# Buffer rotation for the first macro's outputs, and the completion handshake of the outputs moved jointly by Vector, Pool and Scalar

A Trainium2 kernel in Tile, reviewed for correctness before it was run.

## The reference

~~~python
import numpy as np
def setup_inputs():
    return {
        "x": np.random.randn(8192, 8192).astype(np.float32),
        "k": 1,
    }
def reference(x: np.ndarray, k: int) -> np.ndarray:
    return np.rot90(x, k)
import numpy as _np_drawn
_drawn = setup_inputs
def setup_inputs():
    _np_drawn.random.seed(146725708)
    return _drawn()
~~~

## The kernel before

This version passed the check below.

~~~python
import copy
import concourse.bass as bass
import concourse.tile as tile
from concourse import mybir
P = 128
R = 1024
T = R // P
W = 4096
G = 4
J = W // (G * P)
CH = G * P
F = G * R
SLOTS = T * J - 1
Q = 32
BY_DVE = 3
BY_POOL = 9
BY_PE = [0, 4]
EARLY = range(T + 2)
BOTH = EARLY[-4:]
END = T
H = 2
LAND = 2
OUTS = 3
LINE = 1024
TURN = [[1, 2, 0, 1, 0, 2, 1, 0], [2, 1, 0, 2, 0, 1, 2, 0]]
TIGHT = 4
HEAD = 224
def whole_reads(nc):
    for fn in nc.m.functions:
        for block in fn.blocks:
            for n, ins in enumerate(block.instructions):
                if not isinstance(ins, mybir.InstDMACopy):
                    continue
                src = ins.ins[0]
                ap = [list(d) for d in src.ap]
                if len(ap) == 3 and ap[2][0] == 1 and ap[1][0] == ap[2][1]:
                    ap = [ap[0], [1, 1], [1, ap[1][1] * ap[2][1]]]
                    block.instructions[n] = copy.replace(
                        ins,
                        ins=[copy.replace(src, ap=ap)],
                        ant_dge_precooked=False,
                    )
class Place:
    def __init__(self, out, top, rows, left, cols):
        self.out, self.top, self.rows, self.left, self.cols = out, top, rows, left, cols
    def at(self, shift):
        cols = bass.ds(self.left + shift, self.cols)
        return self.out[self.top : self.top + self.rows, cols].rearrange(
            "(g m) f -> m g f", m=P
        )
    def key(self):
        return (self.top, self.rows, self.cols)
def key_of(v):
    if isinstance(v, bass.AP):
        return (v.tensor.name, v.offset, str(list(v.ap)))
    if isinstance(v, Place):
        return v.key()
    return str(v)
class Op:
    def __init__(self, name, args, kwargs):
        self.name, self.args, self.kwargs, self.inc = name, args, kwargs, None
    def then_inc(self, sem, n=1):
        assert self.inc is None
        self.inc = (sem, n)
    def key(self):
        if self.name == "wait_ge":
            return (self.name, str(self.args[0]))
        named = sorted((k, key_of(v)) for k, v in self.kwargs.items())
        return (self.name, [key_of(v) for v in self.args], named, str(self.inc))
    def run(self, e, shift=0, value=None):
        if self.name == "wait_ge":
            e.wait_ge(self.args[0], self.args[1] if value is None else value)
            return
        kwargs = {k: v.at(shift) if isinstance(v, Place) else v for k, v in self.kwargs.items()}
        i = getattr(e, self.name)(*self.args, **kwargs)
        if self.inc:
            i.then_inc(*self.inc)
class Program:
    def __init__(self):
        self.parts, self.now = {}, None
    def part(self, kk):
        self.now = self.parts.setdefault(kk, [])
    def __getattr__(self, name):
        def record(*args, **kwargs):
            op = Op(name, args, kwargs)
            self.now.append(op)
            return op
        return record
    def play(self, nc, e, first=None, times=0):
        span = range(first, first + 2 * times) if times else range(0)
        for kk, ops in self.parts.items():
            if kk not in span:
                for op in ops:
                    op.run(e)
            elif kk == first:
                self.loop(nc, e, first, times)
    def loop(self, nc, e, first, times):
        turns = [
            [op for kk in (first + 2 * i, first + 2 * i + 1) for op in self.parts[kk]]
            for i in range(times)
        ]
        for i, ops in enumerate(turns):
            assert len(ops) == len(turns[0]), (str(e.engine), i, len(ops), len(turns[0]))
            for a, b in zip(ops, turns[0]):
                assert a.key() == b.key(), (str(e.engine), i, a.key(), b.key())
        with nc.Fori(1, times + 1, engines=[e.engine]) as i:
            passed = nc.alloc_semaphore("passed") if e is nc.gpsimd else None
            waited = False
            for ops in zip(*turns):
                op = ops[0]
                if waited and op.name != "wait_ge" and passed is not None:
                    e.sem_inc(passed, 1)
                waited = op.name == "wait_ge"
                if op.name == "wait_ge":
                    n = [o.args[1] for o in ops]
                    step = n[1] - n[0]
                    assert n == [n[0] + k * step for k in range(times)]
                    assert n[0] > 0 and step >= 0
                    op.run(e, value=i * step + (n[0] - step) if step else n[0])
                    continue
                left = [v.left for o in ops for v in o.kwargs.values() if isinstance(v, Place)]
                if left:
                    step = left[1] - left[0]
                    assert left == [left[0] + k * step for k in range(times)]
                    op.run(e, shift=i * step - step)
                else:
                    op.run(e)
def slot(kk, t, j):
    return t * J + j if kk % 2 == 0 else j * J + t
def kernel_body(tc: tile.TileContext, x: bass.AP, k: bass.AP, out: bass.AP):
    nc = tc.nc
    assert k == 1, f"only k=1 supported, got {k}"
    nc.at_finalize(whole_reads)
    N, M = x.shape
    dt = x.dtype
    macros = [(r0, c0) for r0 in range(0, N, R) for c0 in range(0, M, W)]
    KK = len(macros)
    n_out = KK * J
    n_load = KK * T
    assert T == J
    outs = [(kk, range(T), [j]) for kk in range(KK - 1) for j in range(J)]
    wide = T // END
    for t in range(0, T, END):
        outs.append((KK - 1, range(t, t + END), range(wide)))
    outs += [(KK - 1, range(T), [j]) for j in range(wide, J)]
    assert len(outs) == n_out
    outs = [(*o, [(j, g * P) for j in reversed(o[2]) for g in range(G)]) for o in outs]
    def by_pe(kk):
        if kk in (0, KK - 1):
            return list(range(J))
        return BY_PE if kk < KK - 2 else [*range(0, J, 2), J - 1]
    def in_quadrants(kk, j):
        return j not in by_pe(kk)
    moved = [in_quadrants(kk, js[0]) for kk, _, js, _ in outs]
    FIRST = [n_out - J, n_out - J + 1]
    parts, evicted, seen = {}, {}, 0
    for n, (kk, ts, js, blocks) in enumerate(outs):
        if moved[n]:
            continue
        rows = len(ts) * P
        end = len(blocks) * rows
        ends = [F // H, F - CH, F] if kk < KK - 1 else [F // H, end]
        if kk < KK - 1 and js[0] == J - 1:
            ends = [F // H, F // H + rows, F]
        spans = [range(lo, hi, P) for lo, hi in zip([0, *ends], ends)]
        halves = [(i + (kk == KK - 1)) % H for i in range(len(spans))]
        order = [seen + i for i in range(len(spans))]
        if n in FIRST:
            tiles = [range(T // 2), range(T // 2, T)]
            if n == FIRST[0]:
                tiles = [range(T // 2), range(T // 2, T - 1), [T - 1]]
            spans = [[g * rows + t * P for g in range(G) for t in few] for few in tiles]
            halves = [1, 0, 0][: len(spans)]
            order = [seen, seen + 1, seen + 3] if n == FIRST[0] else [seen - 1, seen + 1]
        elif kk < KK - 1 and js[0] == 0:
            tiles = [range(T // 2), range(T // 2, T - 1), [T - 1]]
            spans = [[g * rows + t * P for g in range(G) for t in few] for few in tiles]
        parts[n] = []
        for span, h, k in zip(spans, halves, order):
            cols = [
                f
                for f in span
                if kk == KK - 1 or js[0] < J - 1 or ts[f % rows // P] < T - 1
            ]
            parts[n].append((k, h, tuple(cols)))
            evicted[k] = seen
            seen += 1
    def moved_until(n):
        return sum(moved[: n + 1])
    def turned_until(n):
        return sum(len(parts[i]) for i in range(n + 1) if i in parts)
    head = nc.alloc_sbuf_tensor("head", [P, HEAD], dt)
    ident, scratch = head[:, :P], head[:, P : P + 1]
    bufs = [nc.alloc_sbuf_tensor(f"buf{i}", [P, F], dt) for i in range(LAND + OUTS)]
    ring = nc.alloc_sbuf_tensor("ring", [P, SLOTS * CH], dt)
    for b in bufs:
        assert nc.lookup_mloc(b).addr % LINE == 0
    ps = [
        nc.alloc_psum_tensor(f"ps{h}", [P, F // H], mybir.dt.float32)
        for h in range(H)
    ]
    corner = ps[1][:, F // H - CH :]
    s_id = nc.alloc_semaphore("s_id")
    s_land = [nc.alloc_semaphore(f"s_land{i}") for i in range(LAND + OUTS)]
    s_store = [nc.alloc_semaphore(f"s_store{i}") for i in range(LAND + OUTS)]
    s_rev = nc.alloc_semaphore("s_rev")
    s_half = nc.alloc_semaphore("s_half")
    s_ev = nc.alloc_semaphore("s_ev")
    s_corner = nc.alloc_semaphore("s_corner")
    s_freed = nc.alloc_semaphore("s_freed")
    s_dve = nc.alloc_semaphore("s_dve")
    s_act = nc.alloc_semaphore("s_act")
    s_pool = nc.alloc_semaphore("s_pool")
    def load_buf(m):
        if m < T:
            return m % (LAND + OUTS)
        return LAND + 2 if m == T else (m - T - 1) % LAND
    def out_buf(n):
        e = n - (KK * J - J)
        if e < 0:
            return LAND + TURN[n // J % 2][n % J]
        ends = [load_buf(n_load - 2)]
        ends += [LAND + i for i in reversed(range(OUTS))]
        ends += [load_buf(n_load - 1)]
        return ends[e % len(ends)]
    def once(e):
        seen = {}
        def wait(sem, n):
            if seen.get(sem, 0) < n:
                seen[sem] = n
                e.wait_ge(sem, n)
        return wait
    def room_for(wait, n):
        b = out_buf(n)
        stores = [i for i in range(n) if out_buf(i) == b]
        loads = [i for i in range(n_load) if load_buf(i) == b]
        if stores:
            wait(s_store[b], 16 * len(stores))
        elif loads:
            taken(wait, loads[-1])
    def tight(n):
        return n < n_out - J and n % J == TIGHT
    def taken(wait, m):
        kk, t = divmod(m, T)
        wait(s_rev, max(rev[m, j] for j in range(J)))
        if t == T - 1 and kk < KK - 1:
            wait(s_corner, kk + 1)
    def strides(js, unit):
        for n in range(len(js), 0, -1):
            if len(js) % n:
                continue
            step = js[1] - js[0] if n > 1 else 1
            jump = js[n] - js[0] if n < len(js) else 0
            if js == [js[0] + i * jump + k * step for i in range(len(js) // n) for k in range(n)]:
                return [[jump * unit, len(js) // n]] * (n < len(js)) + [[step * unit, n]]
    def split(js):
        while js:
            n = max(n for n in range(1, len(js) + 1) if strides(js[:n], 1))
            yield js[:n]
            js = js[n:]
    pieces, rev = {}, {}
    done = 0
    for m in range(n_load):
        kk, t = divmod(m, T)
        here = by_pe(kk)
        rest = [j for j in range(J) if j not in here]
        if kk == KK - 1:
            got = [here] if t < T - 1 else [here[:wide], here[wide:-1], here[-1:]]
        elif t < T - 1:
            got = [here, rest]
        else:
            inner = [j for j in here if 0 < j < J - 1]
            got = [here[:1], [j for j in rest if j < J - 1], [J - 1], inner]
        got = [part for js in got for part in split(js)]
        pieces[m] = got
        for js in got:
            done += 1
            for j in js:
                rev[m, j] = done
    def at(v, first, dims):
        return bass.AP(
            tensor=v.tensor, offset=v[:, first : first + 1].offset, ap=[v.ap[0], *dims]
        )
    def landed(b, js):
        return at(bufs[b][:], (js[0] + 1) * CH - 1, [*strides(js, CH), [-1, CH]])
    def chunk(kk, t, js):
        if (kk, t, js[0]) == (KK - 1, T - 1, J - 1):
            return at(ring[:], 0, [[CH, 1], [1, CH]])
        places = [slot(kk, t, j) for j in js]
        assert max(places) < SLOTS
        return at(ring[:], places[0] * CH, [*strides(places, CH), [1, CH]])
    def moves(n, share):
        kk, ts, (j,), _ = outs[n]
        rows = len(ts) * P
        places = [slot(kk, t, j) for t in ts if (t, j) != (T - 1, J - 1)]
        ((step, tiles),) = strides(places, CH)
        for a, q in share:
            yield (
                at(
                    bufs[out_buf(n)][q * Q : q * Q + Q, :],
                    a * Q,
                    [[rows, G], [P, tiles], [1, Q]],
                ),
                at(
                    ring[a * Q : a * Q + Q, :],
                    places[0] * CH + q * Q,
                    [[P, G], [step, tiles], [1, Q]],
                ),
            )
    pairs = [(a, q) for a in range(P // Q) for q in range(P // Q)]
    def load(e, m, queue):
        r0, c0 = macros[m // T]
        b = load_buf(m)
        rows = slice(0, P)
        if m in BOTH:
            rows = slice(0 if queue is nc.sync else 1, P, 2)
        r = r0 + m % T * P
        e.dma_start(
            out=bufs[b][rows, :], in_=x[r : r + P, c0 : c0 + W][rows, :]
        ).then_inc(s_land[b], 16)
    def queues(m):
        if m in BOTH:
            return [nc.sync, nc.scalar]
        return [nc.scalar if m in EARLY and m % 2 else nc.sync]
    def load_in_turn(e, m, queue):
        if queue not in queues(m):
            return
        last = [i for i in range(m) if load_buf(i) == load_buf(m)]
        taken(e.wait_ge, last[-1])
        load(e, m, queue)
    def landings(m):
        return 16 * sum(1 + (i in BOTH) for i in range(m + 1) if load_buf(i) == load_buf(m))
    def turned_in(n):
        kk, _, (j,), _ = outs[n]
        return rev[kk * T + T - 1 - (j == J - 1), j]
    with tc.tile_critical():
        for m in range(LAND + OUTS):
            for e in queues(m):
                load(e, m, e)
    tc.close()
    tc.compile()
    def by_gpsimd(e):
        e.part(-1)
        e.memset(ident, 0.0).then_inc(s_id, 1)
        e.wait_ge(s_id, 1)
        e.affine_select(
            out=ident,
            in_=ident,
            compare_op=mybir.AluOpType.not_equal,
            fill=1.0,
            base=0,
            pattern=[[-1, P]],
            channel_multiplier=1,
        ).then_inc(s_id, 1)
        wait = once(e)
        for n, (kk, _, js, _) in enumerate(outs):
            e.part(kk)
            if moved[n]:
                room_for(wait, n)
                wait(s_rev, turned_in(n))
                for c, (to, of) in enumerate(moves(n, pairs[BY_DVE : BY_DVE + BY_POOL])):
                    if c == BY_POOL - 1:
                        wait(s_act, moved_until(n))
                        wait(s_dve, moved_until(n))
                    i = e.tensor_copy(out=to, in_=of)
                i.then_inc(s_pool, 1)
    def by_sync(e):
        for m in range(LAND + OUTS, n_load):
            load_in_turn(e, m, nc.sync)
    def by_vector(e):
        wait = once(e)
        for m in range(n_load):
            kk, t = divmod(m, T)
            e.part(kk)
            b = load_buf(m)
            n = m - T
            if n >= 0 and moved[n]:
                room_for(wait, n)
                wait(s_rev, turned_in(n))
                for to, of in moves(n, pairs[:BY_DVE]):
                    i = e.tensor_copy(out=to, in_=of)
                i.then_inc(s_dve, 1)
            e.wait_ge(s_land[b], landings(m))
            if n >= 0:
                if moved[n]:
                    e.wait_ge(s_pool, moved_until(n))
                else:
                    e.wait_ge(s_half, turned_until(n))
            for js in pieces[m]:
                if (m, js[0]) == (n_load - 1, J - 1):
                    e.wait_ge(s_half, turned_until(KK * J - J))
                if kk < KK - 1 and (t, js[0]) == (T - 1, J - 1):
                    wait(s_rev, rev[m, 0])
                    e.tensor_copy(
                        out=at(bufs[b][:], 0, [[CH, 1], [1, CH]]), in_=landed(b, js)
                    ).then_inc(s_rev, 1)
                    continue
                turn = e.transpose if in_quadrants(kk, js[0]) else e.tensor_copy
                turn(out=chunk(kk, t, js), in_=landed(b, js)).then_inc(s_rev, 1)
    def in_turn():
        for n in parts:
            if n == FIRST[0]:
                early, late = parts[n], parts[FIRST[1]]
                yield n, early[:2]
                yield FIRST[1], late[:1]
                yield n, early[2:]
                yield FIRST[1], late[1:]
            elif n != FIRST[1]:
                yield n, parts[n]
    def by_tensor(e):
        e.part(-1)
        wait = once(e)
        e.wait_ge(s_id, 2)
        used = {}
        for n, some in in_turn():
            kk, ts, js, blocks = outs[n]
            e.part(kk)
            rows = len(ts) * P
            order = [(part, f) for part in some for f in part[2]]
            if js[0] == 0 and kk < KK - 1:
                late = parts[n][-1]
                order.sort(key=lambda o: (o[0] == late, o[1] % rows, o[1]))
            last = dict(order)
            for part, f in order:
                _, h, cols = part
                j, off = blocks[f // rows]
                t = ts[f % rows // P]
                if kk < KK - 1 and js[0] == 0 and f == parts[n][-1][2][0]:
                    m = kk * T + T - 1
                    wait(s_rev, rev[m, J - 1])
                    wait(s_freed, kk)
                    for g in range(G):
                        i = e.transpose(
                            corner[:, g * P : g * P + P],
                            bufs[load_buf(m)][:, g * P : g * P + P],
                            ident,
                        )
                    i.then_inc(s_corner, 1)
                if n == KK * J - J and h:
                    wait(s_freed, KK - 1)
                if used.get(h, part) != part:
                    wait(s_ev, evicted[used[h][0]] + 1)
                wait(s_rev, rev[kk * T + t, j])
                if part == parts[n][0] and f == last[part] and n != FIRST[1] and not tight(n):
                    room_for(wait, n)
                to = cols.index(f) * P
                i = e.transpose(
                    ps[h][:, to : to + P],
                    chunk(kk, t, [j])[:, 0, off : off + P],
                    ident,
                )
                if f == last[part]:
                    i.then_inc(s_half, 1)
                    used[h] = part
    def by_scalar(e):
        e.part(-1)
        wait = once(e)
        e.wait_ge(s_id, 2)
        e.copy(scratch, ident[:, :1])
        for m in EARLY[LAND + OUTS :]:
            load_in_turn(e, m, nc.scalar)
        for n, (kk, ts, js, blocks) in enumerate(outs):
            e.part(kk)
            r0, c0 = macros[kk]
            rows = len(ts) * P
            b = out_buf(n)
            if moved[n] or tight(n) or n == FIRST[1] or (kk < KK - 1 and js[0] == J - 1):
                room_for(wait, n)
            todo = list(moves(n, pairs[BY_DVE + BY_POOL :])) if moved[n] else []
            for to, of in todo[:1]:
                e.copy(to, of)
            if kk < KK - 1 and js[0] == J - 1:
                e.wait_ge(s_corner, kk + 1)
                e.copy(
                    at(bufs[b][:], rows - P, [[rows, G], [1, P]]),
                    at(corner, 0, [[P, G], [1, P]]),
                ).then_inc(s_freed, 1)
            if moved[n]:
                for to, of in todo[1:]:
                    i = e.copy(to, of)
                i.then_inc(s_act, 1)
                e.wait_ge(s_pool, moved_until(n))
            else:
                for k, h, cols in parts[n]:
                    e.wait_ge(s_half, k + 1)
                    run, deep = len(cols) * P, 1
                    if cols[-1] - cols[0] >= run:
                        run = P * sum(f // rows == cols[0] // rows for f in cols)
                        deep = len(cols) * P // run
                    e.copy(
                        at(bufs[b][:], cols[0], [[rows, deep], [1, run]]),
                        at(ps[h][:], 0, [[run, deep], [1, run]]),
                    ).then_inc(s_ev, 1)
                e.wait_ge(s_ev, turned_until(n))
            groups = len(blocks)
            top = M - c0 - js[0] * CH - groups * P
            left = r0 + ts[0] * P
            e.dma_start(
                out=Place(out, top, groups * P, left, rows),
                in_=bufs[b][:, : groups * rows].rearrange("m (g f) -> m g f", f=rows),
            ).then_inc(s_store[b], 16)
    by_sync(nc.sync)
    for e, by, first, times in (
        (nc.gpsimd, by_gpsimd, 1, 6),
        (nc.vector, by_vector, 2, 6),
        (nc.tensor, by_tensor, 2, 6),
        (nc.scalar, by_scalar, None, 0),
    ):
        program = Program()
        by(program)
        program.play(nc, e, first, times)
    last = {out_buf(n): n for n in range(n_out)}
    for b in sorted(last, key=last.get):
        nc.sync.wait_ge(s_store[b], 16 * sum(out_buf(n) == b for n in range(n_out)))
_INS = ['x', 'k']
_OUTS = [((8192, 8192), 'float32')]
_NUMBERS = {'k': 1}
def kernel(**inputs):
    import numpy as _np
    import concourse.bacc as _bacc
    import concourse.tile as _tile
    from concourse import mybir as _mybir
    from concourse.bass_utils import run_bass_kernel_spmd as _run
    nc = _bacc.Bacc("TRN2", target_bir_lowering=False, num_devices=1)
    arrays, args = {}, []
    for name in _INS:
        if name in _NUMBERS:
            args.append(_NUMBERS[name])
            continue
        a = _np.ascontiguousarray(inputs[name])
        if a.dtype.kind in "iu":
            a = a.astype(_np.int64)
        arrays[f"in_{name}_dram"] = a
        args.append(nc.dram_tensor(f"in_{name}_dram", a.shape, _mybir.dt.from_np(a.dtype), kind="ExternalInput").ap())
    for i, (shape, dtype) in enumerate(_OUTS):
        dt = _mybir.dt.from_np(_np.dtype(dtype))
        args.append(nc.dram_tensor(f"out_{i}_dram", shape, dt, kind="ExternalOutput").ap())
    with _tile.TileContext(nc) as tc:
        kernel_body(tc, *args)
    r = _run(nc, [arrays], core_ids=[0])
    got = tuple(r.results[0][f"out_{i}_dram"] for i in range(len(_OUTS)))
    return got[0]
~~~

## The change

The change gives the first eight outputs their own buffer order, `START`, so that output 1 takes the landing buffer that frees early and output 4 no longer needs the late room check. It also drops `s_dve`. Pool no longer waits for Vector's share of a moved output. Scalar starts the store once Vector has finished the first reversal of tile `n + T`, which comes after Vector's own copies and after its wait on `s_pool`.

~~~diff
--- before.py
+++ after.py
@@ -21,8 +21,9 @@
 H = 2
 LAND = 2
 OUTS = 3
 LINE = 1024
+START = [1, 0, 2, 1, 0, 2, 1, 0]
 TURN = [[1, 2, 0, 1, 0, 2, 1, 0], [2, 1, 0, 2, 0, 1, 2, 0]]
 TIGHT = 4
 HEAD = 224
 def whole_reads(nc):
@@ -207,9 +208,8 @@
     s_half = nc.alloc_semaphore("s_half")
     s_ev = nc.alloc_semaphore("s_ev")
     s_corner = nc.alloc_semaphore("s_corner")
     s_freed = nc.alloc_semaphore("s_freed")
-    s_dve = nc.alloc_semaphore("s_dve")
     s_act = nc.alloc_semaphore("s_act")
     s_pool = nc.alloc_semaphore("s_pool")
     def load_buf(m):
         if m < T:
@@ -217,9 +217,9 @@
         return LAND + 2 if m == T else (m - T - 1) % LAND
     def out_buf(n):
         e = n - (KK * J - J)
         if e < 0:
-            return LAND + TURN[n // J % 2][n % J]
+            return LAND + (START if n < J else TURN[n // J % 2])[n % J]
         ends = [load_buf(n_load - 2)]
         ends += [LAND + i for i in reversed(range(OUTS))]
         ends += [load_buf(n_load - 1)]
         return ends[e % len(ends)]
@@ -238,9 +238,9 @@
             wait(s_store[b], 16 * len(stores))
         elif loads:
             taken(wait, loads[-1])
     def tight(n):
-        return n < n_out - J and n % J == TIGHT
+        return J <= n < n_out - J and n % J == TIGHT
     def taken(wait, m):
         kk, t = divmod(m, T)
         wait(s_rev, max(rev[m, j] for j in range(J)))
         if t == T - 1 and kk < KK - 1:
@@ -360,9 +360,8 @@
                 wait(s_rev, turned_in(n))
                 for c, (to, of) in enumerate(moves(n, pairs[BY_DVE : BY_DVE + BY_POOL])):
                     if c == BY_POOL - 1:
                         wait(s_act, moved_until(n))
-                        wait(s_dve, moved_until(n))
                     i = e.tensor_copy(out=to, in_=of)
                 i.then_inc(s_pool, 1)
     def by_sync(e):
         for m in range(LAND + OUTS, n_load):
@@ -377,10 +376,9 @@
             if n >= 0 and moved[n]:
                 room_for(wait, n)
                 wait(s_rev, turned_in(n))
                 for to, of in moves(n, pairs[:BY_DVE]):
-                    i = e.tensor_copy(out=to, in_=of)
-                i.then_inc(s_dve, 1)
+                    e.tensor_copy(out=to, in_=of)
             e.wait_ge(s_land[b], landings(m))
             if n >= 0:
                 if moved[n]:
                     e.wait_ge(s_pool, moved_until(n))
@@ -478,9 +476,9 @@
             if moved[n]:
                 for to, of in todo[1:]:
                     i = e.copy(to, of)
                 i.then_inc(s_act, 1)
-                e.wait_ge(s_pool, moved_until(n))
+                e.wait_ge(s_rev, rev[n + T, pieces[n + T][0][0]])
             else:
                 for k, h, cols in parts[n]:
                     e.wait_ge(s_half, k + 1)
                     run, deep = len(cols) * P, 1
~~~

## The check

The check is the build for the chip, then a run in the instruction-level simulator with its race detector on. The run must end, and the outputs must be finite and agree with the reference within bounds. The ways it can end:

A. it passes
B. a data race: two accesses to the same memory (SBUF, PSUM or DRAM) that nothing orders, a PSUM bank conflict among them
C. a semaphore race: a wait that different increments can meet, or an increment or clear that is not ordered with a wait and can change what the wait sees
D. deadlock or hang: instructions wait on each other for ever, whether the build finds the cycle, the simulator stops, or the run times out
E. NaN or inf turns up in an output or on the way
F. wrong values: finite, but they differ from the reference by more than the check allows
G. a read of memory that was never written or still holds another tile's data, or an access out of bounds
H. the build refuses the kernel: no space, an operand or instruction that the hardware rules do not allow, or a check of the builder such as low-precision accumulation
I. the chip stops the program with an error

## The review, before the run

**Store of a moved output (three writers, one DMA reader).** Pool waits for `s_act` before its last copy, so `s_pool` covers Pool and Scalar. Vector runs its three copies, then `e.wait_ge(s_pool, moved_until(n))`, then the first piece of tile `n + T` with `then_inc(s_rev, 1)`. Scalar's new `e.wait_ge(s_rev, rev[n + T, pieces[n + T][0][0]])` therefore covers Vector's copies, by in-order completion on one engine, and Pool's copies through Vector. The old code already relied on in-order completion: only the last of several copies raised `s_dve`, `s_act` or `s_pool`. `s_rev` has one incrementer, Vector. Moved outputs end in macro 14, so `n + T` is at most 125 and the index exists.

**Ring slots.** Output `n = (kk, j)` reads the slots that tile `n + T` overwrites, because `slot` swaps `t` and `j` between macros. Pool's and Scalar's reads are still covered by `s_pool`. Vector's own reads used to be covered too, through `s_dve`, Pool and `s_pool`. Now only Vector's program order separates `e.tensor_copy(out=to, in_=of)` from `turn(out=chunk(...))`.

That is a same-engine write after read on an in-order engine. The Trainium skill's VectorE page says the next operation, if it is held, does not start before the pipe empties, and it measures staleness only for read after write. The old code does place a self-wait on another such pair, `wait(s_rev, rev[m, 0])` before the corner copy. A detector that wants a semaphore even here would report it. This place deserves the least trust.

**Deadlock.** The store of `n` now also needs load `n + T` landed. That load waits for `taken(m - 2)`: Vector's pieces of tile `n + 6`, plus `s_corner` when that tile is the last of its macro. For `j = 1`, `s_corner` comes from PE during output `8*kk`, which needs `s_freed` from Scalar's corner copy at output `8*kk - 1`. Scalar issues that copy before its own new wait. Vector's first piece of `n + T` needs `s_pool(n)`, which needs `s_act(n)`, raised before Scalar waits. No cycle found.

**START.** Buffer counts over the first eight outputs stay 3, 3, 2 for bufs 2, 3, 4, so every later `s_store` threshold and the affine steps of the loops are unchanged.
- Output 1 goes to buf 2, used by loads 2 and 7. `taken(7)` waits for all of `rev[7, j]`, including the corner copy, and for `s_corner >= 1`, which PE raised in output 0. The largest `rev[7, j]` is the piece holding j = 1, which output 1 needs anyway.
- Output 2 goes to buf 4, used by loads 4 and 8. `rev[8, *]` needs `s_half >= 3` from output 0. Scalar issues its halves of the loads up to tile 9 before its output loop. Safe.
- Outputs 3 to 7 wait for 16, 16, 16, 32 and 32 on bufs 3, 2, 4, 3 and 2. These match the earlier stores 0; 1; 2; 0 and 3; 1 and 4.

**tight.** Output 4 now has its room check on PE, before the last transpose of its first part. Scalar receives it through `s_half`, as outputs 3 and 5 do. Macro 0 is outside every loop, so the `key()` assertions do not see the change.

**Loop recording.** Pool loses one wait per moved output and Vector loses one `then_inc`, alike in every turn. The `passed` increments keep their places, since a wait on `s_act` still precedes the last copy. Scalar is unrolled, so its new wait need not be affine.

**PSUM, shapes, numerics.** PSUM parts, banks, access patterns and the arithmetic are untouched. `s_dve` has no remaining user.

Chances: A 0.58, B 0.33, C 0.02, D 0.03, E 0.005, F 0.015, G 0.01, H 0.005, I 0.005.

Forecast: A

## The result

The version failed with a data race.

~~~text
RaceCondition: Single-core race (core 0)
WRITE(ring) without proper synchronization with prior op READ(ring) which is DVE instruction #32, but this WRITE is only synchronized with DVE instructions through #29.
Prior Instruction I-771 : DVE TensorCopy wait:S[s_rev]>=R[DVE_tmp_768] out=[dt.float32@buf3_set:[[4096, 32], [128, 32], [1, 32]]] in=[dt.float32@ring_set+4096:[[32256, 32], [128, 4], [512, 8], [1, 32]]] 
Current Instruction I-778 : DVE TensorCopy wait:S[s_pool]>=R[DVE_tmp_775] out=[dt.float32@ring_set+4096:[[32256, 128], [2048, 2], [1, 512]]] in=[dt.float32@buf0_set+511:[[4096, 128], [2048, 2], [-1, 512]]]  update:S[s_rev]++1
~~~

## The repair

A later version passed the same check. Against the failing version:

~~~diff
--- before.py
+++ after.py
@@ -210,6 +210,7 @@
     s_corner = nc.alloc_semaphore("s_corner")
     s_freed = nc.alloc_semaphore("s_freed")
     s_act = nc.alloc_semaphore("s_act")
+    s_dve = nc.alloc_semaphore("s_dve")
     s_pool = nc.alloc_semaphore("s_pool")
     def load_buf(m):
         if m < T:
@@ -377,11 +378,13 @@
                 room_for(wait, n)
                 wait(s_rev, turned_in(n))
                 for to, of in moves(n, pairs[:BY_DVE]):
-                    e.tensor_copy(out=to, in_=of)
+                    i = e.tensor_copy(out=to, in_=of)
+                i.then_inc(s_dve, 1)
             e.wait_ge(s_land[b], landings(m))
             if n >= 0:
                 if moved[n]:
                     e.wait_ge(s_pool, moved_until(n))
+                    e.wait_ge(s_dve, moved_until(n))
                 else:
                     e.wait_ge(s_half, turned_until(n))
             for js in pieces[m]:
~~~

## Which parts matter

Each of these was run through the same check:

- only the part of the repair at lines 213 to 213 (from `s_pool = nc.alloc_semaphore("s_pool")`) of the failing version: failed with a data race, as before
- the repair without its part at lines 380 to 380 (from `e.tensor_copy(out=to, in_=of)`) of the failing version: deadlocked ("DeadlockException: Deadlock detected! / simulate(): machine quiescent with 15 timeline(s) still parked — deadlock: /   core 0 I-133: parked on SemWait { wait: SyncWait { sync_type: semaphore, id: 111, ant_name: Some("s_rev"), wait_mode: sem_ge_imm, wait_value: Some(33), wait_reg: None }, receive_overhead_ns: 0 }")
- the repair without its part at lines 385 to 385 (from `else:`) of the failing version: failed with a data race, as before

## Why

**The fault.** Vector reads ring slots for a moved output and then overwrites those slots with the next macro's tile. After the change, nothing it waits on says that its own reads have finished. In the old code the ordering ran out through Pool and back:

- Vector's last copy raised `s_dve`.
- Pool held its last copy behind `wait(s_dve, moved_until(n))`.
- Vector then passed `e.wait_ge(s_pool, moved_until(n))`.

The change deletes the first two lines. The remaining wait on `s_pool` covers only Pool's and Scalar's reads.

The new Scalar wait on `s_rev` orders Scalar's store after Vector. It does not order Vector's write after Vector's read.

**The message, counted out.** These are Vector's data instructions, numbered from 1.

- Macro 0 sends every column to PE. Tiles 0 to 6 have one piece each and tile 7 has three, 10 in all.
- Macro 1 has two pieces for each of tiles 8 to 14. Tile 15 has five: `[0]`, `[1,2,3]`, `[5,6]`, `[7]`, `[4]`. That is 19 more, 29 in all. No output of macro 0 is moved, so no copies come in between.
- Vector's loop starts with macro 2. In its first trip, tile 16 gives #30 and #31, and its output 8 is not moved.
- Tile 17 goes with output 9, the first moved output. Its three copies are #32, #33 and #34, and the first piece of tile 17 is #35.

The access patterns agree:

- The read starts at ring element 4096 and covers slots 8 to 15 on 32 partitions. That is pair (0, 0) of output 9, written into buf3.
- The write goes to slots 8 and 12 on 128 partitions from buf0 at 511. That is columns 0 and 4 of tile 17.

The bytes overlap.

The figure #29 also follows. Load 17 reuses buf0, last used by load 15, so SP issues it after `taken(15)`, which is `s_rev` at 29. Vector learns of #29 by waiting for that load. Its own `s_rev` wait before the copies is for `turned_in(9)`, only 26. No wait reaches #32.

**The repair.** `i.then_inc(s_dve, 1)` sits on the last of the three copies. `e.wait_ge(s_dve, moved_until(n))` makes Vector wait for it before the first piece of tile `n + T`. One increment on #34 covers #32 and #33; the kernel that passed before relied on the same pattern.

The runs of parts show that the increment and the wait are both needed; the allocation only supplies the semaphore they name:

- The allocation alone still races.
- The allocation and increment without the wait still race.
- The allocation and wait without the increment deadlock.

In that deadlock, Vector's code for tile 17 has the copies, then the waits on `s_land`, `s_pool` and `s_dve`, then two pieces raising `s_rev` to 32 and 33. `s_dve` stays at 0, so Vector stops before the pieces with `s_rev` at 31. The printed waiter wants 33. That fits SP, which waits in `taken(17)` before load 19. The message does not name the engine.

The repair puts in a real dependency, met by the copies completing. It is not a way round the checker.

**Unrelated lines.** `START`, the new bound in `tight` and Scalar's wait on `s_rev` all stand in the version that passed. Pool's wait on `s_dve` did not have to come back.

**Not settled.** Scalar's new wait passed only together with the self-wait. Whether the store would have been accepted in the failing version is not shown. Putting back the old Pool wait and increment alone should also restore the path (not run).

## On a chip

Harm on a chip is not shown. The Trainium skill's page on DVE scalar operands and state across instructions has Vector's queue as one in-order queue. Between two instructions, the Trainium skill's page "VectorE: DVE Perf Modes" measures stale data only for a read after a write. This is a write after a read: the reported pair has two copies in between, but the last copy, #34, reads some of the same bytes directly before the write. The perf-modes page also says that the drain between operations is no visibility fence, so it does not prove the order safe, and no hardware run is shown.

## The review in hindsight

The review found the exact pair: "Now only Vector's program order separates `e.tensor_copy(out=to, in_=of)` from `turn(out=chunk(...))`." It called this the place deserving least trust and gave B 0.33, then forecast A.

The step that went wrong is the weighing: "a same-engine write after read on an in-order engine" was taken as more likely accepted than not. The review left open what the check accepts and cited the evidence, `wait(s_rev, rev[m, 0])` before the corner copy, as a self-wait on "another such pair", but gave it too little weight. Piece `[0]` reads the first chunk of `bufs[b]`, and the corner copy then writes that chunk, both on Vector. It is a same-engine write after read, and the passing kernel pays a semaphore wait for it.

The review had also seen that the old `s_dve` path through Pool covered Vector's own reads. Counting `s_rev` would have confirmed that no wait covers those reads, though not what the check accepts: the waits in front of the first write of tile 17 reach 29, and Vector's reads come after instruction 31.

The deadlock analysis, the `START` buffer counts and the reading of Scalar's new wait are consistent with the repaired version passing.

## What to carry to other kernels

When a handshake between engines is removed, list every pair it ordered, including the path that leaves an engine and returns to it. That return leg may be the only thing ordering the engine's own earlier reads before its later writes. Here the race detector did not take Vector's program order as that ordering, and the version that passed has an increment on the last read and a wait by Vector before the write. If a passing kernel already waits on its own semaphore for such a pair, expect an ordering to be needed for the new one too: a wait or an explicit drain, or a path of waits through another engine and back.
